# A change to a kernel

A Trainium2 kernel in raw Bass. Each change is traced through the code before it is run; then its result is given, and at the end why.

## The inputs

From the reference program:

~~~python
D_MODEL = 1024
BATCH = 1
SEQ = 128
DEPTH = 1
DEC_BATCH = 1
DEC_SEQ = 1024
PAST_LEN = 128
GRID_W = 64
GLA_HEADS = 4
GLA_KEY = D_MODEL // 2
GLA_VAL = D_MODEL
GLA_DK = GLA_KEY // GLA_HEADS
GLA_DV = GLA_VAL // GLA_HEADS
GATE_RANK = 16
GLA_TAU = 16.0
GLA_CHUNK = 64
S5_WIDTH = D_MODEL
S5_GROUP = 16
S5_GROUPS = S5_WIDTH // S5_GROUP
S5_STATE = 64
S5_CHUNK = 128
LRU_WIDTH = 3 * D_MODEL // 2
LRU_BLOCK = 128
LRU_BLOCKS = LRU_WIDTH // LRU_BLOCK
LRU_CONV = 4
LRU_C = 8.0
MLP_HIDDEN = 4 * D_MODEL
ALPHA = (2.0 * DEPTH) ** 0.25
BETA = (8.0 * DEPTH) ** -0.25
IN_WIDTHS = (GLA_KEY, GLA_KEY, GLA_VAL, GLA_VAL, 2 * GATE_RANK, S5_WIDTH, LRU_WIDTH, LRU_WIDTH, 3 * D_MODEL)
IN_COLS = sum(IN_WIDTHS)
kernel_name = "hybrid_gla_s5_rglru_flow_step"
F32 = jnp.float32
~~~

The reference program's inputs, by name, type and shape:

~~~text
x_prompt: float32 [1, 128, 1024]
x_sample: float32 [1, 1024, 1024]
state_gla: float32 [1, 1, 2, 4, 128, 256]
state_s5_re: float32 [1, 1, 2, 64, 64]
state_s5_im: float32 [1, 1, 2, 64, 64]
state_lru: float32 [1, 1, 2, 1536]
c: float32 [1, 1024]
c_ctx: float32 [1024]
w_ada: float32 [1, 1024, 6144]
b_ada: float32 [1, 6144]
w_in: float32 [1, 1024, 10272]
gla_w_gate: float32 [1, 2, 16, 512]
gla_b_gate: float32 [1, 2, 512]
gla_norm_g: float32 [1, 1024]
s5_lam_re: float32 [1, 2, 64, 64]
s5_lam_im: float32 [1, 2, 64, 64]
s5_log_step: float32 [1, 2, 64]
s5_b_re: float32 [1, 64, 64, 16]
s5_b_im: float32 [1, 64, 64, 16]
s5_c_re: float32 [1, 64, 16, 64]
s5_c_im: float32 [1, 64, 16, 64]
s5_d: float32 [1, 1024]
s5_w_glu: float32 [1, 1024, 1024]
lru_conv_w: float32 [1, 4, 1536]
lru_conv_b: float32 [1, 1536]
lru_w_a: float32 [1, 2, 12, 128, 128]
lru_b_a: float32 [1, 2, 1536]
lru_w_i: float32 [1, 2, 12, 128, 128]
lru_b_i: float32 [1, 2, 1536]
lru_lam: float32 [1, 2, 1536]
w_br_gla: float32 [1, 1024, 1024]
w_br_s5: float32 [1, 1024, 1024]
w_br_lru: float32 [1, 1536, 1024]
w_out: float32 [1, 1024, 1024]
ln1_g: float32 [1, 1024]
ln1_b: float32 [1, 1024]
ln2_g: float32 [1, 1024]
ln2_b: float32 [1, 1024]
w_mlp_in: float32 [1, 1024, 4096]
w_mlp_out: float32 [1, 4096, 1024]
~~~

## The kernel

This version passes the check below. Parts that the changes do not touch are left out, as marked.

~~~python
from contextlib import ExitStack
import numpy as np
import concourse.bass as bass
from concourse import mybir
F32 = mybir.dt.float32
F32R = mybir.dt.float32r
I32 = mybir.dt.int32
ALU = mybir.AluOpType
ACT = mybir.ActivationFunctionType
P = 128
D = 1024
KD = D // P
# ... lines 13 to 39 left out
GROUPS = 64
# ... lines 41 to 62 left out
        self.eng, self.sem, self.base, self.per, self.n = eng, sem, i * per, per, 0
# ... lines 64 to 91 left out
        self.run = sb("run", [P, T], mybir.dt.bfloat16)
        self.hi, self.lo = sb("gla_hi", [P, UW], F32R), sb("gla_lo", [P, UW], F32R)
class Merge:
# ... lines 95 to 104 left out
    def alloc_sems(self):
        def sem(name):
            return self.nc.alloc_semaphore(name=f"lead_{name}")
        self.y_out = [sem(f"y_out{s}") for s in range(2)]
# ... lines 109 to 113 left out
        self.sems = self.y_out + self.gate_out + [self.fin_out] + self.y_in + self.w_in + [self.w_hi, self.w_lo, self.y_hi, self.y_lo, self.last_mm,
# ... lines 115 to 139 left out
        self.core = core
# ... lines 141 to 191 left out
def modulate_and_lru(core, hhi, hlo, mod, lctx, gctx):
    nc, dram = core.nc, core.dram
    with ExitStack() as ctx:
# ... lines 195 to 200 left out
        S = Stream(core, "lru")
# ... lines 202 to 241 left out
        (params_in, lw_in, lw_hi_done, lw_done, zero_done, z_done, c_done, dve_s, act_s, x_mm, x_free, y_mm,
         y_free, g_mm, g_free, conv_done, xh_done, xl_done, tanh_done, s_done, f_done, b_done, dir_done, y_done,
         y_out, fin_out) = (
            sem(n) for n in (
                "params_in", "lw_in", "lw_hi_done", "lw_done", "zero_done", "z_done", "c_done", "dve_s", "act_s",
                "x_mm", "x_free", "y_mm", "y_free", "g_mm", "g_free", "conv_done", "xh_done", "xl_done",
                "tanh_done", "s_done", "f_done", "b_done", "dir_done", "y_done", "y_out", "fin_out"))
# ... lines 249 to 262 left out
        with nc.Block() as block:
            @block.sync
            def _(sync):
                sync.sem_inc(S.split_done, 2)
                def source(u):
                    return dram["lru_units"][u] if u < NEXT else dram["gla_units"][u - NEXT]
# ... lines 269 to 279 left out
                def load_row(m):
                    if m >= NSR:
                        sync.wait_ge(row_used, 2 * (m - NSR + 1))
                    sync.dma_start(wrow[m % NSR][:], dram["w_ada_rows"][m]).then_inc(wrow_in[m % NSR], 16)
# ... lines 284 to 289 left out
                def store_y(i):
                    sync.wait_ge(y_done, i + 1)
                    sync.dma_start(dram["y_lru"][i + 1], y[:]).then_inc(y_out, 16)
# ... lines 293 to 296 left out
                for m in range(3):
                    load_row(m)
                    load_col(m + 1)
                load_row(3)
# ... lines 301 to 306 left out
                load_row(4)
                load_col(5)
                load_row(5)
                load_col(6)
                load_pixels(3)
                load_row(6)
# ... lines 313 to 337 left out
                sync.wait_ge(y_out, 16 * LBLK)
# ... lines 339 to 371 left out
            def _(pe):
# ... lines 373 to 395 left out
                def gates(i, first, count):
# ... lines 397 to 419 left out
                for i in range(LBLK):
                    for b in range(NB):
                        if i + 1 < LBLK:
                            x_band(i + 1, b)
                        gates(i, 4 * b, 4)
# ... lines 425 to 583 left out
            def _(dve):
# ... lines 585 to 641 left out
                def combine(i):
                    for d, at_t in ((0, TC - 1), (1, 0)):
                        st.mark(dve.tensor_copy(fin[:, d, i:i + 1], ht[d][:, at_t:at_t + 1]))
                    if i:
                        dve.wait_ge(y_out, 16 * i)
# ... lines 647 to 720 left out
def gla(core, hhi, hlo, pre, lam):
    nc, dram = core.nc, core.dram
    with ExitStack() as ctx:
# ... lines 724 to 728 left out
        S = Stream(core, "gla")
        whi = S.hi + [pre.hi]
        wlo = S.lo + [pre.lo]
        glr, params, q, run = pre.glr, pre.params, pre.q, pre.run
# ... lines 733 to 766 left out
        y_out = [sem(f"y_out{b}") for b in range(NB)]
# ... lines 768 to 882 left out
        with nc.Block() as block:
            @block.sync
            def _(sync):
# ... lines 886 to 906 left out
                def store_y(h, j):
# ... lines 908 to 910 left out
                    sync.dma_start(dram["y_gla"][2 * h + 2 + w][:, cols], o[h % 2][:, w, cols]).then_inc(y_out[b], 16)
# ... lines 912 to 939 left out
                for b in range(NB):
                    sync.wait_ge(y_out[b], 32 * HEADS)
# ... lines 942 to 1173 left out
            def _(dve):
# ... lines 1175 to 1224 left out
                def collect(h, s):
                    d, n = STEPS[s]
                    dve.wait_ge(o_mm, NSTEP * h + s + 1)
                    if d == 0 and n % NB == 0 and h >= 2:
                        dve.wait_ge(y_out[n // NB], 32 * (h - 1))
# ... lines 1230 to 1352 left out
NBT = GROUPS // G4
LAGS = SCH + 1
KW = SCH * S5I
def s5_and_gates(core, hhi, hlo, lam, merge):
    nc, dram = core.nc, core.dram
    with ExitStack() as ctx:
# ... lines 1359 to 1370 left out
        LAST = NBT
        RESET = (NCC, NCS)
        S = Stream(core, "s5")
        S.raw, S.hi, S.lo = S.raw[::-1], S.hi[::-1], S.lo[::-1]
# ... lines 1375 to 1449 left out
        y_out, gate_out, fin_out, merge.yb = merge.y_out, merge.gate_out, merge.fin_out, yb[(NBT - 1) % 2]
# ... lines 1451 to 1469 left out
        for n in range(LAST + 1):
            if n + 1 < NBT:
                T_ITEM.append(count)
                count += 2
            if n < NBT:
# ... lines 1475 to 1479 left out
        with nc.Block() as block:
            @block.sync
            def _(sync):
# ... lines 1483 to 1545 left out
                for n in range(LAST + 1):
                    for u in units_from(n):
                        load_unit(u)
                    if n + 1 < NBT:
# ... lines 1550 to 1555 left out
                    if n == NBT - 1:
# ... lines 1557 to 1560 left out
                        sync.wait_ge(item_done, T_ITEM[NBT - 1] + 1 + 1)
                        sync.wait_ge(w_done, NBT)
                        for k in range(Merge.LEAD):
                            sync.dma_start(lead_raw[k], dram["y_lru"][k + 1]).then_inc(merge.y_in[k], 16)
                    if n < NBT:
# ... lines 1566 to 1582 left out
                    if n == NBT - 1:
# ... lines 1584 to 1588 left out
                    elif n:
                        sync.wait_ge(item_free, Y_ITEM[n - 1] + 1 + 1)
                        m = n - 1
                        for t in range(SCH):
                            dst = dram["y_d"][m * G4 * S5I:(m + 1) * G4 * S5I].rearrange("(g i) t c -> i g t c", i=S5I)[:, :, t, :]
                            sync.dma_start(dst, yb[m % 2][t * S5I:(t + 1) * S5I]).then_inc(y_out[m % 2], 16)
                    if n < NBT - 1:
                        state_weights()
            @block.gpsimd
            def _(pool):
# ... lines 1599 to 1628 left out
                for n in range(LAST + 1):
# ... lines 1630 to 1633 left out
                    if n + 2 < NBT:
# ... lines 1635 to 1643 left out
            def _(pe):
# ... lines 1645 to 1695 left out
                def outputs(n):
# ... lines 1697 to 1700 left out
                    if n == NBT - 1:
                        pe.wait_ge(w_free, NBT)
                    for x in range(2):
                        bk = item(Y_ITEM[n] + x) if n < NBT - 1 else core.bank[LAST_BANK[x]]
# ... lines 1705 to 1710 left out
                        mm.then_inc(item_done if n < NBT - 1 else merge.last_mm, 1)
# ... lines 1712 to 1728 left out
                for n in range(LAST + 1):
                    if n < NBT:
# ... lines 1731 to 1733 left out
                    if n + 1 < NBT:
# ... lines 1735 to 1737 left out
                    if n < NBT:
# ... lines 1739 to 1746 left out
            def _(act):
# ... lines 1748 to 1776 left out
                def evac_gate(n):
# ... lines 1778 to 1789 left out
                    if b == NB - 1:
                        act.wait_ge(band_free, n + 1)
                        act.dma_start(dram["gates"][j], gate[par][:]).then_inc(gate_out[par], 16)
# ... lines 1793 to 1815 left out
                def evac_y(n):
                    if n >= 2:
                        act.wait_ge(y_out[n % 2], 128 * (n // 2))
# ... lines 1819 to 1856 left out
                for n in range(LAST + 1):
                    for b in bands(n, 0):
                        evac_gate(b)
                    if n + 1 < NBT:
# ... lines 1861 to 1865 left out
                    if n < NBT:
                        evac_k(n)
                        if n + 1 < NBT:
# ... lines 1869 to 1871 left out
                    if n + 1 < NBT:
# ... lines 1873 to 1877 left out
                    if n == NBT - 1:
# ... lines 1879 to 1887 left out
                act.wait_ge(fin_s, 2 * NBT)
                act.dma_start(dram["new_s5"], fins[:]).then_inc(fin_out, 16)
                act.activation(warm[:], ident[:, 0:1], ACT.Gelu_apprx_tanh)
                act.wait_ge(y_out[(NBT - 1) % 2], 128 * ((NBT - 1) // 2))
            @block.vector
            def _(dve):
# ... lines 1894 to 2092 left out
                for n in range(NBT):
# ... lines 2094 to 2101 left out
def merge_and_mlp(core, mod, merge):
    nc, dram = core.nc, core.dram
    with ExitStack() as ctx:
# ... lines 2105 to 2111 left out
        LRU, GLU, GLA_, S5_, OUT = range(5)
# ... lines 2113 to 2117 left out
        core.raw, core.hi, core.lo = merge.raw, merge.hi, merge.lo
        S = Stream(core, "mrg")
# ... lines 2120 to 2122 left out
        scr = sb("mrg_scr", [P, 3 * D])
# ... lines 2124 to 2138 left out
        y_out = [sem(f"y_out{s}") for s in range(2)]
# ... lines 2140 to 2159 left out
        GATED = {LRU: 0, GLA_: 1, S5_: 2}
        WEIGHTS = {GLU: "w_glu", GLA_: "w_br_gla", S5_: "w_br_s5"}
# ... lines 2162 to 2176 left out
        for b, order in enumerate(OUT_ORDER):
# ... lines 2178 to 2220 left out
        for ph, name, off in ((LRU, "y_lru", 1), (GLU, "y_d", 0), (GLA_, "y_gla", 2), (S5_, "y_s5", 0)):
            for k, slot in enumerate(ORDER[ph]):
                loads.append((name, k + off, slot))
        def last_use(ph, slot):
            k = len(ORDER[ph])
            return USED0 + USED[ph] + 7 * k + ORDER[ph].index(slot) + 1
        free_at = ([None] * 12 + [last_use(LRU, s) for s in range(8)] + [last_use(LRU, s) for s in (8, 9, 10, 11)]
                   + [last_use(GLU, s) for s in range(8)] + [last_use(GLA_, s) for s in (8, 9, 10, 11)])
        def ring(f):
            return f % 4, 16 * (f // 4 - 1)
        def turned(tile):
            return tile[:].rearrange("p (t c) -> p c t", t=SCH)
        def issue(act, f):
            if f < len(loads):
                name, tile, _ = loads[f]
                src = dram[name][tile] if name != "y_d" else dram[name][tile * P:(tile + 1) * P].rearrange("p t c -> p (t c)")
                if name == "y_s5":
                    act.wait_ge(y_out[tile % 2], 16 * (tile // 2 + 1))
                act.dma_start(yin[f % 4][:], src).then_inc(yin_in[f % 4], 16)
        def raw_tile(f):
            if f < KD:
                return x1[:, f, :]
            return turned(yin[f % 4]) if loads[f][0] == "y_d" else yin[f % 4][:]
        def fill_act(act, f, src=None, slot=None):
            if src is None:
                src, slot = raw_tile(f), loads[f][2]
                if f >= 14:
                    act.wait_ge(filled, f - 1)
                    issue(act, f + 2)
                if f < KD:
                    act.wait_ge(merge.y_in[f], 16)
                else:
                    act.wait_ge(yin_in[f % 4], ring(f)[1])
                if free_at[f] is not None:
                    act.wait_ge(used, free_at[f])
            dst = yhi[:, slot, :]
            if len(src.shape) == 3:
                dst = dst.rearrange("p (c t) -> p c t", t=SCH)
            act.activation(dst, src, ACT.Copy).then_inc(hi_f, 1)
        def fill_dve(dve, f, src=None, slot=None):
            if src is None:
                src, slot = raw_tile(f), loads[f][2]
            dve.wait_ge(hi_f, f + 1)
            lo, hi = ylo[:, slot, :], yhi[:, slot, :].bitcast(F32)
            if len(src.shape) == 3:
                lo, hi = (x.rearrange("p (c t) -> p c t", t=SCH) for x in (lo, hi))
            dve.tensor_tensor(lo, src, hi, ALU.subtract).then_inc(filled, 1)
        with nc.Block() as block:
            @block.sync
            def _(sync):
                S.prime(sync)
                sync.sem_inc(used, USED0)
                sync.sem_inc(S.split_done, 2)
                sync.sem_inc(S.raw_in[0], 16)
                sync.sem_inc(S.raw_in[1], 16)
                def tile_of(src, idx, q, par):
                    sync.wait_ge(S.bank_free[par], 3 * q + 3)
                    sync.dma_start(gt[par][:], dram[src][bass.ds(idx, 1)].rearrange("a p n -> (a p) n")).then_inc(gt_in[par], 16)
                def lru_units(m):
                    w = dram["w_br_lru"][bass.ds(m, 1)].rearrange("a p n -> (a p) n")
                    S.load(sync, UNIT[LRU] + 2 * m, 0, w[:, 0:UW])
                    S.load(sync, UNIT[LRU] + 2 * m + 1, 1, w[:, UW:UW + 4 * P], 4 * P)
                def tile_unit(ph, m, par):
                    S.load(sync, UNIT[ph] + m, par, dram[WEIGHTS[ph]][bass.ds(m, 1)].rearrange("a p n -> (a p) n"))
                def load_row(a, used_rows):
                    if used_rows is not None:
                        sync.wait_ge(row_used, used_rows)
                    sync.dma_start(wrow, dram["w_ada_rows"][bass.ds(NROW + a, 1)].rearrange("a p n -> (a p) n")).then_inc(row_in, 16)
                for f in range(KD, LBLK):
                    sync.dma_start(yin[f % 4][:], dram["y_lru"][f + 1]).then_inc(yin_in[f % 4], 16)
                lru_units(1)
                sync.wait_ge(merge.fin_out, 16)
                for s in range(2):
                    sync.wait_ge(merge.gate_out[s], 16 * (3 * KD // 2))
                tile_of("gates", 2 * KD, 0, 0)
                tile_of("gates", 2 * KD + 1, 0, 1)
                last = NBT - 1
                sync.wait_ge(merge.last_free, 2)
                for t in range(SCH):
                    dst = dram["y_d"][last * G4 * S5I:(last + 1) * G4 * S5I].rearrange("(g i) t c -> i g t c", i=S5I)[:, :, t, :]
                    sync.dma_start(dst, merge.yb[t * S5I:(t + 1) * S5I]).then_inc(merge.y_out[last % 2], 16)
# ... lines 2302 to 2334 stand in the diff
                def load_x(m):
                    sync.wait_ge(filled, FILL[OUT] + m + 1)
                    sync.dma_start(x1[:, m, :], dram["x_t"][m]).then_inc(x_in[m], 16)
                load(U0)
                load(U0 + 1)
                sync.wait_ge(row_used, 2 * NLATE)
                sync.dma_start(pos_r, dram["pos_r"]).then_inc(pos_in, 16)
                sync.dma_start(pos_c, dram["pos_c"]).then_inc(pos_in, 16)
                for n, name in enumerate(("ln1_g", "ln1_b", "ln2_g", "ln2_b")):
                    sync.dma_start(lnp[:, n, :], dram[name]).then_inc(ln_in, 16)
                load(U0 + 2)
                load_x(4)
                load_x(5)
                load(U0 + 3)
                load_x(0)
                load_x(1)
                load(U0 + 4)
                load_x(2)
                load(U0 + 5)
                load_x(3)
                load_x(6)
                load(U0 + 6)
                load_x(7)
                for u in range(U0 + 7, END):
                    load(u)
                def store_y(b, k0, k1):
                    sync.dma_start(dram["y"].rearrange("k p t -> p k t")[:, k0:k1, band_cols(b)],
                                   x1[:, k0:k1, band_cols(b)]).then_inc(y_stored, 16)
                for b in range(NB):
                    sync.wait_ge(out_done, KD * b + KD // 2)
                    store_y(b, 0, KD // 2)
                    if b < NB - 1:
                        sync.wait_ge(out_done, KD * b + KD)
                        store_y(b, KD // 2, KD)
                sync.wait_ge(out_done, KD * NB - 2)
                store_y(NB - 1, KD // 2, KD - 2)
                sync.wait_ge(last_done, 2)
                store_y(NB - 1, KD - 2, KD)
                sync.wait_ge(y_stored, 32 * NB + 16)
            @block.gpsimd
            def _(pool):
                pool.sem_inc(S.hi_done, 2)
                pool.memset(eps[:], LN_EPS).then_inc(const_done, 1)
                def split(u, par, q, used_at, width=UW):
                    S.split(pool, u, par, q, None, width, (used, used_at + USED0))
                for m in range(1, KD):
                    split(UNIT[LRU] + 2 * m, 0, m, 12 * m - 4)
                    split(UNIT[LRU] + 2 * m + 1, 1, m, 12 * m, 4 * P)
                for ph in (GLU, GLA_, S5_):
                    with pool.Fori(0, 4) as i:
                        for j in range(2):
                            extra = 4 if ph == GLU and j == 0 else 0
                            split(UNIT[ph] + 2 * i + j, j, UNIT[ph] // 2 + i, USED[ph] + 16 * i + 8 * j - 8 + extra)
                pool.wait_ge(row_used, 2 * NLATE)
                pool.memset(ones, 1.0 / D).then_inc(const_done, 1)
                for u in range(U0, END):
                    pool.wait_ge(S.hi_done, u + 1)
                    pool.tensor_tensor(WLO[SLOT[u]], S.raw[u % 2], WHI[SLOT[u]].bitcast(F32),
                                       ALU.subtract).then_inc(S.split_done, 1)
                for n in range(TAIL, len(VISITS)):
                    kind, i, m, b, u = VISITS[n]
                    if m == KD - 1:
                        continue
                    xs, xk = xsum[:, band_cols(b)], x1[:, m, band_cols(b)]
                    pool.wait_ge(dve_free, FREED[n][1])
                    if m == 1:
                        ins = pool.tensor_tensor(xs, x1[:, 0, band_cols(b)], xk, ALU.add)
                    elif m:
                        pool.wait_ge(tail_sum, (KD - 2) * b + m - 1)
                        ins = pool.tensor_tensor(xs, xs, xk, ALU.add)
                    if m:
                        ins.then_inc(tail_sum, 1)
            @block.tensor
            def _(pe):
                def tile_product(ph, i, j):
                    order = ORDER[ph]
                    pe.wait_ge(S.bank_free[j], 12 * ph + 3 * i + 3)
                    for k, slot in enumerate(order):
                        if ph == LRU:
                            u, par, kk = UNIT[ph] + 4 * i + 2 * j + k // 8, k // 8, k % 8
# ... lines 2415 to 2501 left out
            def _(act):
# ... lines 2503 to 2513 left out
                for s in range(2):
                    act.wait_ge(merge.y_out[s], 128 * (NBT // 2))
# ... lines 2516 to 2522 left out
                for m in range(KD):
                    if m < 2:
                        act.wait_ge(S.bank_free[m], 3 + 12 * GLU)
                    else:
                        act.wait_ge(y_out[m % 2], 16 * (m // 2))
# ... lines 2528 to 2537 left out
                    act.dma_start(dram["y_s5"][m], gt[m % 2][:]).then_inc(y_out[m % 2], 16)
# ... lines 2539 to 2610 left out
                for m in range(KD):
# ... lines 2612 to 2615 left out
                    if m >= 4:
                        act.wait_ge(used, last_use(S5_, m))
# ... lines 2618 to 2630 left out
                    if b and x == 3:
                        rstd(b - 1)
                    if b and x >= 5:
                        high(b - 1, (2 * x - 10, 2 * x - 9))
                first = NB * KD
                for n in range(first, AT["out", 0, 0, 0]):
                    evac_in(n)
                    if n == first:
                        high(1, (6, 7))
                        square(2, 2)
                    if n == first + 3:
                        rstd(2)
                        for k in range(KD):
                            high(2, (k,))
                    if first + 5 <= n < first + 5 + NB:
                        for k in range(KD):
                            residual(n - first - 5, k)
                for n in range(AT["out", 0, 0, 0], len(VISITS)):
                    kind, i, x, b, u = VISITS[n]
                    if kind == "in":
                        evac_in(n)
                        continue
                    units_after(n)
                    if i == NHG - 1 and b:
                        if b == 2 and x < 2:
                            for k in range(4 * x, 4 * x + 4):
                                final(0, k)
                        if x == 1:
                            square(NB + b - 1, b - 1)
                        if x == 7:
                            rstd(NB + b - 1)
                square(2 * NB - 1, NB - 1)
                for k in range(2):
                    final(1, k)
                rstd(2 * NB - 1)
                for k in range(2, KD):
                    final(1, k)
                for k in range(KD - 2):
                    final(NB - 1, k)
            @block.vector
            def _(dve):
                st = Chain(dve, dve_s)
                dve.sem_inc(filled, Merge.LEAD)
                for f in range(Merge.LEAD, LBLK):
                    fill_dve(dve, f)
                def dots(a):
                    if a == 0:
                        dve.wait_ge(crow_silu, 1)
                    dve.wait_ge(row_in, 16 * a + 16)
                    for c in range(2):
                        dve.scalar_tensor_tensor(junk, wrow, 1.0, crow[:, c * D:(c + 1) * D], ALU.mult, ALU.mult,
                                                 accum_out=dot[:, a, c:c + 1]).then_inc(row_used, 1)
                        dve.wait_ge(row_used, 2 * a + c + 1)
                def modulation():
                    dve.wait_ge(bada_in, 16)
                    st(dve.tensor_tensor(mod[:, NMOD1:6 * KD, :], dot[:], bada[:].unsqueeze(2).to_broadcast([P, NLATE, 2]), ALU.add))
                    st(dve.tensor_scalar(mod[:, 4 * KD:5 * KD, :], mod[:, 4 * KD:5 * KD, :], 1.0, None, ALU.add))
                def norm_vectors():
                    dve.wait_ge(ln_in, 64)
                    st.mark(dve.tensor_scalar(ga, lnp[:, 0, :], ALPHA, None, ALU.mult))
                    st.mark(dve.tensor_scalar(ba, lnp[:, 1, :], ALPHA, None, ALU.mult))
                    st.mark(dve.tensor_tensor(gmod, mod[:, 4 * KD:5 * KD, :], lnp[:, 0, :].unsqueeze(2).to_broadcast([P, KD, 2]), ALU.mult))
                    st(dve.tensor_tensor(bmod, mod[:, 4 * KD:5 * KD, :], lnp[:, 1, :].unsqueeze(2).to_broadcast([P, KD, 2]), ALU.mult))
                    st(dve.tensor_tensor(bmod, bmod, mod[:, 3 * KD:4 * KD, :], ALU.add))
                    dve.sem_inc(ln_made, 1)
                def gated(ph, m):
                    k = len(ORDER[ph])
                    par = m % 2
                    dve.wait_ge(used, USED0 + USED[ph] + k * (m + 1))
                    dve.wait_ge(gt_in[par], 16 * (4 * GATED[ph] + m // 2 + 1))
                    for b in range(NB):
                        cols = slice(b * BW, (b + 1) * BW)
                        bk, dst, g = core.bank[3 * par + b][:, 0:BW], x1[:, m, cols], gt[par][:, cols]
                        if ph == LRU:
                            ins = dve.tensor_tensor(dst, bk, g, ALU.mult)
                            ins.then_inc(S.bank_free[par], 1)
                        else:
                            st(dve.tensor_tensor(g, bk, g, ALU.mult))
                            dve.tensor_tensor(dst, dst, g, ALU.add).then_inc(S.bank_free[par], 1)
                    dve.wait_ge(S.bank_free[par], 3 * (4 * ph + m // 2) + 6)
# ... lines 2711 to 2719 stand in the diff
                    gated(LRU, m)
                for m in range(KD):
                    dots(KD + m)
                    if m == KD - 1:
                        for f in range(24, 28):
                            fill_dve(dve, f)
                    dve.wait_ge(S.bank_free[m % 2], 12 * GLU + 3 * (m // 2) + 6)
                    for b in range(NB):
                        gm, tmp = gt[m % 2][:, band_cols(b)], core.bank[6 + b % 2][:, 0:BW]
                        st(dve.tensor_tensor(tmp, yhi[:, m, band_cols(b)].bitcast(F32), ylo[:, m, band_cols(b)].bitcast(F32), ALU.add))
                        ins = dve.tensor_tensor(gm, gm, tmp, ALU.mult)
                        if b < NB - 1:
                            st.mark(ins)
                    ins.then_inc(glu_done, 1)
                    dve.wait_ge(glu_done, m + 1)
                    if m < 4:
                        fill_dve(dve, 20 + m)
                for f in range(28, 32):
                    fill_dve(dve, f)
                for m in range(KD):
                    dots(2 * KD + m)
                    if m == KD - 1:
                        for f in range(32, 36):
                            fill_dve(dve, f)
                    gated(GLA_, m)
                for m in range(KD):
                    dots(3 * KD + m)
                    if m == KD - 1:
                        modulation()
                    gated(S5_, m)
                    if m < 4:
                        fill_dve(dve, FILL[OUT] + m, x1[:, m, :], m)
                    if m == KD - 2:
                        for n in range(4, KD - 1):
                            fill_dve(dve, FILL[OUT] + n, x1[:, n, :], n)
                fill_dve(dve, FILL[OUT] + KD - 1, x1[:, KD - 1, :], KD - 1)
                norm_vectors()
                dve.wait_ge(pos_in, 32)
                su = Chain(dve, sum_s)
                def add_grid(n):
                    m = VISITS[n][2]
                    dve.wait_ge(x_in[m], 16)
                    xs = x1[:, m, TC:].rearrange("p (r c) -> p r c", c=GRID_W)
                    dve.tensor_tensor(xs, xs, grid_table(pos_r, pos_c, m), ALU.add).then_inc(pos_added, 1)
                def add_sum(m, b, first):
                    xs = xsum[:, band_cols(b)]
                    if first:
                        su(dve.tensor_copy(xs, x1[:, m, band_cols(b)]))
                    else:
                        su(dve.tensor_tensor(xs, xs, x1[:, m, band_cols(b)], ALU.add))
                def combine(n):
                    kind, i, m, b, u = VISITS[n]
                    dve.wait_ge(act_free, FREED[n][1])
                    if b == 0:
                        dve.wait_ge(pos_added, n + 1)
                    xk = x1[:, m, band_cols(b)]
                    dve.scalar_tensor_tensor(xk, xk, ALPHA, mt[n % 2], ALU.mult, ALU.add).then_inc(mixed, 1)
                    dve.wait_ge(mixed, n + 1)
                    add_sum(m, b, n % KD == 0)
                    if n % KD == KD - 1:
                        dve.sem_inc(xs_done, 1)
                def centre(q, b):
                    dve.wait_ge(mean_mm, q + 1)
                    for half in range(2):
                        xb = x1[:, half * KD // 2:(half + 1) * KD // 2, band_cols(b)]
                        dve.tensor_tensor(xb, xb, core.bank[6][:, 0:BW].unsqueeze(1).to_broadcast([P, KD // 2, BW]),
                                          ALU.subtract).then_inc(cent_done, 1)
                def spread(q):
                    dve.wait_ge(sq_done, 2 * q + 2)
                    if q:
                        dve.wait_ge(var_mm, q)
                    for half in (4, 2):
                        st(dve.tensor_tensor(sq[:, 0:half], sq[:, 0:half], sq[:, half:2 * half], ALU.add))
                    dve.tensor_tensor(qs, sq[:, 0], sq[:, 1], ALU.add).then_inc(qs_done, 1)
                def spread_halves(q):
                    dve.wait_ge(var_mm, q)
                    for half in range(2):
                        dve.wait_ge(sq_done, 2 * q + half + 1)
                        s4 = sq[:, half * KD // 2:(half + 1) * KD // 2]
                        st(dve.tensor_tensor(s4[:, 0:2], s4[:, 0:2], s4[:, 2:4], ALU.add))
# ... lines 2800 to 2895 left out
        core = Core(nc, ctx, dram)
# ... lines 2897 to 2924 left out
def layout(a):
# ... lines 2926 to 2929 left out
    q, k, v, r, glr, u, lx, ly, gates = part
# ... lines 2931 to 2939 left out
    ulx, uly, ug = units(lx, slice(None)), units(ly, slice(None)), units(gates, slice(None))
    out["lru_units"] = np.stack([ulx, uly], axis=1).reshape(2 * LBLK, P, UW)
# ... lines 2942 to 2994 left out
SCRATCH = {"gates": (3 * KD, P, T), "y_lru": (LBLK + 1, P, T), "y_gla": (KD + 2, P, T), "y_s5": (KD, P, T),
           "u_d": (D, SCH, NCH), "y_d": (D, SCH, NCH),
           "s5_tab": (NBT, P, 2, G4, NCH), "kd": (GROUPS, S5I, 2 * SCH - 1, S5I)}
# ... lines 2998 to 3017 left out
~~~

## The check

Each version is built for the chip and then run in the instruction-level simulator with its race detector on. The run must end, and the outputs must be finite and agree with the reference within bounds. A version can fail by a data race, a semaphore race, a deadlock, NaN or inf, wrong values, a read of memory that it has not written, or a refusal by the build. The simulator fills memory that was never written with NaN and refuses most reads of bytes that still belong to an earlier tile.

## Change 1, to the kernel above

~~~diff
--- before.py
+++ after.py
@@ -2302,33 +2302,35 @@
                 sync.wait_ge(merge.y_out[0], 128 * (NBT // 2))
                 sync.dma_start(crow, dram["crow"].rearrange("c d -> (c d)").partition_broadcast(P)).then_inc(crow_in, 16)
                 sync.dma_start(bada[:], dram["bada"][:, NMOD1:6 * KD]).then_inc(bada_in, 16)
-                for m in range(2, 4):
+                lru_units(2)
+                tile_of("gates", 2 * KD + 2, 1, 0)
+                sync.wait_ge(merge.y_out[1], 128 * (NBT // 2))
+                load_row(0, None)
+                lru_units(3)
+                tile_of("gates", 2 * KD + 3, 1, 1)
+                for m in range(4, KD):
                     lru_units(m)
                     tile_of("gates", 2 * KD + m, m // 2, m % 2)
-                load_row(0, None)
-                lru_units(4)
-                tile_of("gates", 2 * KD + 4, 2, 0)
-                for m in range(5, KD):
-                    lru_units(m)
-                    tile_of("gates", 2 * KD + m, m // 2, m % 2)
-                    for a in (2 * m - 9, 2 * m - 8):
+                    for a in (2 * m - 7, 2 * m - 6):
                         load_row(a, 2 * a)
                 for m in range(2):
                     tile_unit(GLU, m, m)
-                load_row(7, 14)
                 for m in range(2, KD):
                     tile_unit(GLU, m, m % 2)
-                    load_row(6 + m, 12 + 2 * m)
-                for m in range(2):
-                    tile_unit(GLA_, m, m)
-                    load_row(14 + m, 28 + 2 * m)
+                    load_row(7 + m, 14 + 2 * m)
+                tile_unit(GLA_, 0, 0)
+                load_row(15, 30)
+                tile_unit(GLA_, 1, 1)
+                tile_unit(GLA_, 2, 0)
+                load_row(16, 32)
                 for s in range(2):
                     sync.wait_ge(y_out[s], 16 * (KD // 2))
-                for n in range(2 * KD):
-                    if n >= 1 and n + 1 < 2 * KD:
-                        tile_unit((GLA_, S5_)[(n + 1) // KD], (n + 1) % KD, (n + 1) % 2)
+                tile_of("gates", 0, 4 * GLA_, 0)
+                for n in range(1, 2 * KD):
                     ph, m = (GLA_, S5_)[n // KD], n % KD
                     tile_of("gates", n, 4 * ph + m // 2, m % 2)
+                    if n + 2 < 2 * KD:
+                        tile_unit((GLA_, S5_)[(n + 2) // KD], (n + 2) % KD, n % 2)
                     load_row(2 * KD + n, 4 * KD + 2 * n)
                 def load(u):
                     S.load(sync, u, u % 2, source(u))
@@ -2711,9 +2713,9 @@
                     if ph == S5_:
                         dve.sem_inc(merged_done, 1)
                 for m in range(KD):
-                    if m >= 4:
-                        dots(2 * m - 8)
-                        dots(2 * m - 7)
+                    if 3 <= m < KD - 1:
+                        dots(2 * m - 6)
+                        dots(2 * m - 5)
                     if m == KD - 1:
                         for f in range(12, 20):
                             fill_dve(dve, f)
~~~

### Trace

1. The diff, in order.
   - After `crow` and `bada`, sync issues `lru_units(2)`, gate 2, a new wait on `merge.y_out[1]`, row 0, `lru_units(3)` and gate 3.
   - `m` in 4..7 loads units, gate `m` and rows `2m-7`, `2m-6` into the single `wrow`.
   - The GLU part drops row 7 as a separate load and loads rows `7+m`.
   - The GLA_ head loads tile 0, row 15, tiles 1 and 2, then row 16, all before the `y_out` waits.
   - The last loop runs n = 1..15, with gate 0 hoisted and units taken at `n + 2` with parity `n % 2`.
   - DVE takes `dots(2m-6)` and `dots(2m-5)` for m = 3..6 instead of `2m-8`, `2m-7` for m = 4..7.

2. Row coverage. Sync loads 0; then (1,2), (3,4), (5,6), (7,8); then 9..14 for m = 2..7; then 15, 16; then 17..31 for n = 1..15. That is each of 0..31 once, ascending. The thresholds are `2 * a` in every case: `14 + 2m` for a = 7+m, 30 for 15, 32 for 16, and `4*KD + 2n` = 32+2n for 16+n. DVE consumes 0,1 | 2,3 | 4,5 | 6,7, then 8..15, 16..23, 24..31. `dots(a)` waits `row_in` >= 16a+16. Since `load_row(a)` waits for `row_used` >= 2a, only one row DMA is in flight, so a partial count from another row cannot meet the wait. The overwrite of `wrow` also follows both reads of row a-1.

3. Can the added wait on `merge.y_out[1]` be met? The eight `y_d` stores of block `last` increment `merge.y_out[last % 2]` earlier on this same queue. The act engine already waits `128 * (NBT // 2)` for both s. The stores of the other blocks were issued in the S5 block. The value is therefore reachable, and the wait depends on nothing later on sync.

4. Is row 0 written into bytes still being read? It used to come after gate 3 (`bank_free[1]` >= 6, so after `gated(1)`). It now comes after gate 2 (`bank_free[0]` >= 6, after `gated(0)`) and after `y_out[1]`. The placement of `wrow` is left out. The earlier DMAs printed as possibly outstanding are the gates, `fin`, and the y stores of both parities. Sync has waited for `gate_out`, `fin_out`, `y_out[0]` and now `y_out[1]`, each at its full count. The Trainium skill (DMA: Bandwidth & Descriptors) says that only the full increment shows the data landed, and these are full counts. No conflict appears in the printed lines.

5. DVE m = 3 now stalls in `dots(0)` and `dots(1)` before `gated(LRU, 3)`. Is there a cycle? Row 0 is behind gate 2, which needs `gated(0)`: done. Row 1 is behind `lru_units(3)`, gate 3 (`gated(1)`), `lru_units(4)` and gate 4. Gate 4 has q = 2, so `bank_free[0]` >= 9, meaning `gated(2)`, which is before m = 3 on DVE. The units of tile 4 need the raw slots split for tile 3. Those pool splits want `used` at 32 and 36, which is product 2; it needs `bank_free[0]` >= 6, `gated(0)`. The inside of `S.load` is left out, but this is the reuse order its two raw slots call for. Row 1 then waits for `dots(0)`. No edge returns to `gated(3)`.

6. Middle trip, DVE m = 5, `dots(4)` and `dots(5)`. Row 4 comes at sync m = 5 after gate 5 (`bank_free[1]` >= 9, `gated(3)`). Row 5 comes at sync m = 6 after gate 6 (`bank_free[0]` >= 12, `gated(4)`) and units of tile 6, whose slots need splits at `used` 56 and 60, product 4, itself needing `gated(2)`. All are earlier. Last trip, m = 6: `dots(7)` needs row 7, behind gate 7 (`bank_free[1]` >= 12, `gated(5)`) and units 7 (product 5, `gated(3)`). Row 8 then waits `row_used` >= 16, met by `dots(7)`.

7. Does `dots(0)` now arrive before `crow_silu` can? Its producer is among left-out act lines. Act fill 12 waits for `last_use(LRU, s)`, in product 7, which needs `gated(5)`, which in the passing order came after `dots(0)`. The silu must thus precede fill 12 on act. Fills up to 11 are matched by DVE before its m loop. One product phase earlier makes no cycle from the visible waits.

8. `junk` has no printed placement. If it lies in PSUM banks 6 and 7, products and `gated` use banks 0..5, and row 0 follows `merge.last_free` >= 2, so `dots(0)` is ordered behind the last S5 readers. At m = 7 the dots have gone, and fills 12..19 follow `gated(6)` directly. They need product 7, whose units sync loaded before row 7, so nothing is short.

9. GLU. DVE m = 0 uses row 8, already issued. For m = 1, row 9 follows unit GLU 2, whose slot waits for split GLU 0 at `USED[GLU] - 4`, inside LRU product 7. A middle trip: row 12 for DVE m = 4 follows unit GLU 5, which waits for split 3 (`USED + 16`, products 0 and 1). Row 15 for m = 7 follows unit GLA_ 0, slot of GLU 6, split at `USED + 40`, products 0..4. All precede DVE m = 7, so each row can arrive.

10. GLA_ 2 is loaded ahead of the `y_out` waits. Its slot needs split GLA_ 0 at `USED[GLA_] - 8`, products GLU 0..6. GLU product 6 needs `bank_free[0]` >= 24, the release after GLU tile 4; nothing there needs sync beyond units and rows already issued. Row 16 needs `dots(15)`, which has its row by then. The `y_out` waits at 64 still stand before gate 0, so `gt` is not overwritten while its `y_s5` stores read it. This closes both the slot and gate questions.

11. Final loop. Gate 0: q = `4 * GLA_` = 8, the old value for n = 0, `bank_free[0]` >= 27. Units: n = 1 gives GLA_ 3 parity 1; n = 5 gives GLA_ 7 parity 1; n = 6 gives S5_ 0 parity 0; n = 13 gives S5_ 7 parity 1; n = 14, 15 none. With tiles 0, 1, 2 loaded before, each unit appears once, in order. Trip n: gate n needs `gated(n-2)`; unit n+2 needs split n, products through n-2; row 16+n needs `dots` of row 15+n. DVE step n needs that row before `gated(n)`, and all three conditions are earlier. At DVE GLA_ m = 7, fills 32..35 need product GLA_ 7, whose unit came at n = 5. At n = 15 only gate 15 and row 31 remain, waiting for `gated` 13 and `dots(30)`.

12. Weighing: operands and shapes are unchanged; only order and counts moved, and these agree. The riskiest new access is the earlier row 0 write into `wrow`, closed by `sync.wait_ge(merge.y_out[1], 128 * (NBT // 2))` with the earlier full waits. The tightest stall, DVE at m = 3, resolves through `gated(2)`. The residual doubt is the left-out placement of `wrow` and `junk`. The forecast is that the version passes.

Verdict before the run: it passes the check (chance of passing: 88 in 100).

### Result

The version passed the check. It also gave the right result on a Trainium2 chip.

## Why change 1 passed

A near version failed with a data race:

~~~text
RaceCondition: Single-core race (core 0)
WRITE(mrg_scr) without proper synchronization with prior op READ(yb1) that updates lead_y_out1 to 912, but this WRITE only waited on lead_y_out1 >= 896 since its last clear or decrement (32 increments before that are not counted). Both are SDMA packets (numbered per (queue, engine) ring, over the whole run, in the order their producers registered them): prior is packets on HWDGE queue of SP (qSPDynamicHW) engines 0,1,2,3,4,5,6,7,8,9,10,11,12,13,14,15 (#753 on engine 0); current is packets on HWDGE queue of SP (qSPDynamicHW) engines 0,1,2,3,4,5,6,7,8,9,10,11,12,13,14,15 (#766 on engine 0): the  [cut]
[cut]
~~~

From that version to this one:

~~~diff
--- before.py
+++ after.py
@@ -2305,4 +2305,5 @@
                 lru_units(2)
                 tile_of("gates", 2 * KD + 2, 1, 0)
+                sync.wait_ge(merge.y_out[1], 128 * (NBT // 2))
                 load_row(0, None)
                 lru_units(3)
~~~

The tightest place is the earlier `load_row(0, None)`. It writes `wrow`, and the near version's message shows that such a write to `mrg_scr` lands on bytes that the last S5 block's stores read from `yb1`.

Those stores are the `SCH` DMAs from `merge.yb`, issued earlier on the same SP queue. The message puts one of them at `lead_y_out1` = 912, while the later write was covered only to 896. Thus 896 is the count of the blocks before, and 912 is one more store's 16. The writer is likely row 0, as the added wait stands directly before it.

`sync.wait_ge(merge.y_out[1], 128 * (NBT // 2))` demands the full count, and is the only line that differs from the near version. Queue order did not replace it for these two DMAs: the message reports them although both are on the HWDGE queue of SP, and the Trainium skill's DMA page says that the full completion count does order them. The neighbouring wait on `merge.y_out[0]` covers the other parity only.

In the kernel before, row 0 stood after `lru_units(3)` and gate 3. Some wait on that path carried the ordering; which one is not printed. In the near version `lru_units(2)` and gate 2 (`S.bank_free[0]` >= 6) did not carry it. Nothing later on sync is needed to meet the new wait.

The trace in hindsight. The forecast was right, and by the real cause. Step 4 decided it, with step 3 showing the wait can be met and step 12 naming the row 0 write and its closing line.

Step 9 is false in one count: "split at `USED + 40`, products 0..4". For GLU with j = 0, `extra` is 4, so split 6 waits for 48 - 8 + 4 = 44, four uses into product 5. That product needs `bank_free[1]` >= 21, the release after GLU tile 3, so row 15 still arrives.

Steps 5, 7 and 8 rested on left-out lines: the inside of `S.load`, the `crow_silu` producer and the place of `junk`. The pass settles for this version that they cause no reported fault. The near message confirms that the `mrg_scr` write and `yb1` conflict, which step 4 had left open.

To carry over. When a DMA load into reused scratch is issued earlier, a safe check is that the load is ordered, by a wait on the issuing queue or by one that it follows from, behind the full completion count of every earlier DMA that may still read those bytes, of both parities.
